# A change to a kernel

A Trainium2 kernel in raw Bass. Each change is traced through the code before it is run; then its result is given, and at the end why.

## The inputs

From the reference program:

~~~python
D_MODEL = 1024
BATCH = 1
SEQ = 256
DEPTH = 1
PLE_DIM = 256
D_FF = 2816
FFN_RES_WEIGHT = 0.5
NORM_EPS = 1e-6
Q_BLOCK = 128
MLA_HEADS = 8
MLA_NOPE = 64
MLA_ROPE = 32
MLA_QK = MLA_NOPE + MLA_ROPE
MLA_V = 64
Q_LORA = 384
KV_LORA = 256
ROPE_BASE = 10000.0
SB_HEADS = 8
SB_HEAD_DIM = 64
SB_WIDTH = SB_HEADS * SB_HEAD_DIM
MLA_WIDTH = MLA_HEADS * MLA_V
COL_CQ = Q_LORA
COL_CKV = KV_LORA
COL_KROPE = MLA_ROPE
COL_SB = 3 * SB_WIDTH
COL_GATES = 2 * D_MODEL
IN_COLS = COL_CQ + COL_CKV + COL_KROPE + COL_SB + COL_GATES
SPLITS = list(np.cumsum([COL_CQ, COL_CKV, COL_KROPE, COL_SB])[:])
CHUNK = 64
EPS = 1e-6
N_HEADS = 16
N_KV_HEADS = 4
HEAD_DIM = 64
ROPE_DIM = HEAD_DIM // 4
ROPE_THETA = 500000.0
IDX_HEADS = 8
IDX_DIM = 64
TOPK_MAX = 256
SSD_D_INNER = 2 * D_MODEL
SSD_HEAD_DIM = 64
SSD_HEADS = SSD_D_INNER // SSD_HEAD_DIM
SSD_GROUPS = 4
SSD_STATE = 128
SSD_CONV = 4
SSD_XBC = SSD_D_INNER + 2 * SSD_GROUPS * SSD_STATE
N_EXPERT_GROUPS = 4
EXPERTS_PER_GROUP = 8
def setup_inputs(seed=0):
    out = dict(first_inputs(seed))
    for name, value in second_inputs(seed + 1).items():
        if name != "x":
            out[name + "_2"] = value
    return out
def setup_inputs(seed=0):
    import zlib
    import numpy as np
    out = dict(_drawn_inputs(seed))
    spreads = {}
    factors = {'ffn1_norm': 2.852,
     'mix_norm': 2.894,
     'q_latent_norm': 5.7,
     'kv_latent_norm': 4.305,
     'q_head_norm': 6.384,
     'k_head_norm': 5.091,
     'ffn2_norm': 3.634,
     'ple_norm': 45.32,
     'q_norm_2': 41.453,
     'k_norm_2': 45.699,
     'idx_k_norm_2': 15.123,
     'conv_b_2': 3.037,
     'ssd_norm_2': 26.608,
     'b_route_group_2': 31.72,
     'b_route_expert_2': 32.536,
     'd_skip_2': 2.889,
     'ffn_norm_2': 8.0}
    for name, (base, spread) in spreads.items():
        noise = np.random.default_rng([zlib.crc32(name.encode()), seed]).standard_normal(out[name].shape)
        drawn = base * np.exp(spread * noise) if base else spread * noise
        out[name] = __import__('jax').numpy.asarray(drawn.astype(out[name].dtype))
    for name, factor in factors.items():
        out[name] = (out[name] * factor).astype(out[name].dtype)
    return out
~~~

## The kernel

This version passes the check below. Parts that the changes do not touch are left out, as marked.

~~~python
from contextlib import ExitStack
import numpy as np
import concourse.bass as bass
from concourse import mybir
ALU = mybir.AluOpType
ACT = mybir.ActivationFunctionType
F32 = mybir.dt.float32
F32R = mybir.dt.float32r
I32 = mybir.dt.int32
AX = mybir.AxisListType.X
P = 128
T = 256
NT = T // P
# ... lines 14 to 25 left out
DI, SH, SP, SG, SN = 2048, 32, 64, 4, 128
# ... lines 27 to 38 left out
C2_IK = C2_IQ + IH * HD
C2_Z = C2_IK + HD + IH
C2_XBC = C2_Z + DI
C2_DT = C2_XBC + NX * P
C2_GA = C2_DT + SH
C2_GB = C2_GA + D
NSLOT = 3
SLAB = 2048
CONST_AT = {}
def constants():
    j, i = np.arange(P)[:, None], np.arange(P)[None, :]
    wide = lambda a: np.broadcast_to(np.asarray(a, np.float64), (P, np.size(a)))
    ones, zeros = np.ones((P, P)), np.zeros((P, P))
    s = np.arange(T)[None, :]
    half = HD // 4 // 2
    inv2 = 500000.0 ** (-np.arange(half) * 2.0 / (2 * half))
    ang2 = [(np.float32(t * P + np.arange(P))[:, None] * inv2.astype(np.float32)[None, :]).astype(np.float64) for t in range(NT)]
# ... lines 56 to 61 stand in the diff
        ("causal", np.hstack([(i > j) * LOW, zeros, (i > j) * LOW])),
        ("earlier", np.hstack([(j < i) * 1.0, ones, (j < i) * 1.0])),
        ("earlier_bias", np.hstack([(j >= i) * LOW, zeros, (j >= i) * LOW])),
        ("admit", np.hstack([(s[:, :P] // KCHUNK > j // KCHUNK) * LOW, (s // KCHUNK > (j + P) // KCHUNK) * LOW])),
        ("invf", wide(10000.0 ** (-np.arange(0, ROPE, 2) / ROPE))),
        ("cos2", np.hstack([np.cos(a) for a in ang2])),
        ("sin2", np.hstack([np.sin(a) for a in ang2])),
        ("slot", wide(np.arange(P) - FAR)),
        ("group_base", wide(np.arange(EG) * EPG)),
        ("before", wide((np.arange(EPG)[None, :] < np.arange(EPG)[:, None]).ravel())),
    ]
    at = 0
    for name, a in parts:
        CONST_AT[name] = (at, a.shape[1])
        at += a.shape[1]
    return np.hstack([a for _, a in parts]).astype(np.float32)
NCONST = constants().shape[1]
# ... lines 79 to 83 left out
ROWS = [("q_head_norm", QK), ("k_head_norm", QK), ("q_norm_2", HD), ("k_norm_2", HD), ("idx_k_norm_2", HD),
        ("dt_bias_2", SH), ("a_log_2", SH), ("d_skip_2", SH), ("b_route_group_2", EG), ("b_route_expert_2", NE)]
# ... lines 86 to 143 left out
def by_partition(w):
    return np.ascontiguousarray(np.moveaxis(w.reshape(w.shape[:-2] + (w.shape[-2] // P, P, w.shape[-1])), -2, -3))
def laid_out(inputs):
    at = {name: np.asarray(inputs[name]) for name in _INS}
    cols = lambda v: v.reshape(-1, P).T
    out = {"const": constants(), "x": at["x"], "p": at["p"],
           "positions": np.ascontiguousarray(at["positions"].reshape(NT, P).T),
           "gains": np.ascontiguousarray(np.hstack([cols(at[name]) for name, _ in GAINS])),
           "rows": np.hstack([at[name].reshape(1, -1) for name, _ in ROWS])}
    flat = []
    for name, *spec in single_slabs():
        if spec:
            pieces, k0, kc = spec
            flat.append(by_partition(np.hstack([at[w][0][k0 * P:(k0 + kc) * P, lo:hi] for w, lo, hi in pieces])).ravel())
    out["slabs"] = np.concatenate(flat)
    for nm in ("ffn1", "ffn2"):
        w = at[nm + "_w_in"][0].reshape(D, 2, NF, 256)
        out[nm + "_in"] = by_partition(np.transpose(w, (2, 1, 0, 3)))
        out[nm + "_out"] = by_partition(at[nm + "_w_out"][0].reshape(NF, 256, D))
    gate, up, down = (at[w][0].reshape((NE,) + at[w].shape[-2:]) for w in ("w_gate_2", "w_up_2", "w_down_2"))
    out["moe_in"] = by_partition(np.concatenate([gate, up], axis=-1))
    out["moe_out"] = by_partition(down)
    return out
def two_blocks(nc, a, out):
    with ExitStack() as ctx:
        def sb(name, shape, dt=F32, scope=ctx):
            return scope.enter_context(nc.sbuf_tensor("sb_" + name, shape, dt))
        bank = [ctx.enter_context(nc.psum_tensor(f"bank{i}", [P, 512], F32)) for i in range(8)]
# ... lines 172 to 177 left out
        shared = [[("norm_" + k, [(nm + "_" + k, c if nm == "n1" or k not in ("hi", "lo") else NT * c) for nm in norms]) for k, c in
# ... lines 179 to 188 left out
                  [("gate_sig", [("gsig", 4), ("g2sig", 4)]),
# ... lines 190 to 194 left out
                   ("scores", [("sb_z", 8), ("seg_mm", 16)]), ("logs", [("sb_sp", 8), ("seg", 16)]),
# ... lines 196 to 207 left out
        def S(name):
            sem = place.get(name, (name, 0))[0]
            if sem not in sems:
                sems[sem] = ctx.enter_context(nc.semaphore(sem))
            return sems[sem]
        def reach(name, count):
            base = place.get(name, (name, 0))[1]
            return S(name), count + base if base else count
# ... lines 216 to 219 left out
        with ExitStack() as pa:
            Uh = sb("Uh", [P, KD, T], F32R, pa)
            Ul = sb("Ul", [P, KD, T], F32R, pa)
# ... lines 223 to 233 left out
        with ExitStack() as pa:
            sb("beside", [P, 1024], F32, pa)
            hh_last = sb("hh_last", [P, 512], F32R, pa)
            hl_last = sb("hl_last", [P, 512], F32R, pa)
# ... lines 238 to 241 left out
        def const(name, lo=0, hi=None):
            at, n = CONST_AT[name]
            return C[:, at + lo:at + (n if hi is None else hi)]
        ident = const("ident")
# ... lines 246 to 258 left out
        with ExitStack() as p1:
            with ExitStack() as pa:
                CQ = sb("CQ", [P, NT, C1_SQ], F32, pa)
                Lh = sb("Lh", [P, 5, T], F32R, pa)
                Ll = sb("Ll", [P, 5, T], F32R, pa)
# ... lines 264 to 271 left out
            OMh = sb("OMh", [P, 4, T], F32R, p1)
            OMl = sb("OMl", [P, 4, T], F32R, p1)
            OSh = sb("OSh", [P, 4, T], F32R, p1)
            OSl = sb("OSl", [P, 4, T], F32R, p1)
        with ExitStack() as p2:
            with ExitStack() as pa:
                OAh = sb("OAh", [P, 8, T], F32R, pa)
                OAl = sb("OAl", [P, 8, T], F32R, pa)
            G2 = sb("G2", [P, 16, T], F32, p2)
            ssm = sb("ssm", [P, 10, SH], F32, p2)
            with ExitStack() as pa:
                QT2 = sb("QT2", [P, H2 // 2, T], F32, pa)
                KT2 = sb("KT2", [P, KVH2, T], F32, pa)
                IQT = sb("IQT", [P, IH // 2, T], F32, pa)
                IKT = sb("IKT", [P, T], F32, pa)
                V2 = sb("V2", [P, NT, KVH2 * HD], F32, pa)
                SELB = sb("SELB", [P, 384], F32, pa)
            XS = sb("XS", [P, NT, DI], F32, p2)
            CBM = sb("CBM", [P, NT, SG, P], F32, p2)
            pad = sb("pad", [P, P], F32, p2)
            with ExitStack() as pa:
                IQ = sb("IQ", [P, NT, IH, HD], F32, pa)
                K2 = sb("K2", [P, NT, KVH2, HD], F32, pa)
                K2d = sb("K2d", [P, NT, KVH2, 2, HD], F32, pa)
                IKd = sb("IKd", [P, NT, 2, HD], F32, pa)
                IKW = sb("IKW", [P, NT, HD + IH], F32, pa)
            with ExitStack() as pa:
                XC = sb("XC", [P, NX, T], F32, pa)
                G2a = sb("G2a", [P, 8, T], F32, pa)
            with ExitStack() as pa:
                ST = sb("ST", [P, SG, 512], F32, pa)
# ... lines 303 to 308 stand in the diff
        with ExitStack() as p3:
            PICK = sb("PICK", [P, NT, EG + 1, P], F32R, p3)
            PICKT = sb("PICKT", [P, EG + 1, T], F32R, p3)
            SUh = sb("SUh", [P, KD, EG, P], F32R, p3)
            SUl = sb("SUl", [P, KD, EG, P], F32R, p3)
            CW = sb("CW", [P, (EG + 1) * EPG, 1], F32, p3)
            Yh = sb("Yh", [P, D], F32R, p3)
            Yl = sb("Yl", [P, D], F32R, p3)
            PUT = sb("PUT", [P, 4, 512], F32, p3)
            OV = sb("OV", [P, 2], I32, p3)
            with ExitStack() as pa:
                XNh = sb("XNh", [P, NT, D], F32R, pa)
            deep_xnh = sb("deep_xnh", [P, SLAB], F32, p3)
            deep_late = sb("deep_late", [P, SLAB], F32, p3)
            deep_free = sb("deep_free", [P, SLAB], F32, p3)
        Q2 = xn[:, :, :].rearrange("p t (h d) -> p t h d", d=HD)
        BA = xn[:, :, :].rearrange("p t (c n) -> p (t c) n", n=T)
# ... lines 326 to 384 left out
        def part_cols(i):
            kc, ncol = slabs[i][1:] if i not in range_of_loops else (2, SLAB // 2)
            return [slice(lo * ncol, hi * ncol) for lo, hi in parts(kc)]
# ... lines 388 to 405 left out
        def half_lo(i, h):
            if moe <= i < over:
                expert_lo(i, h)
            else:
                c = part_cols(i)[h]
                nc.vector.wait_ge(*reach("hi_done", 2 * i + h + 1))
                nc.vector.tensor_tensor(wlo[:, i % NSLOT, c], raw[:, i % NSLOT, c], whi[:, i % NSLOT, c].bitcast(F32),
                                        ALU.subtract).then_inc(S("lo_done"), 1)
        def split_lo(i, q=None):
            off = 0 if q is None else q
            for h, c in enumerate(part_cols(i)):
                nc.vector.wait_ge(*reach("hi_done", 2 * i + h + 1 + 6 * off))
                nc.vector.tensor_tensor(wlo[:, i % NSLOT, c], raw[:, i % NSLOT, c], whi[:, i % NSLOT, c].bitcast(F32),
                                        ALU.subtract).then_inc(S("lo_done"), 1)
        def expert_hi(i, h):
            c = slice(h * H, (h + 1) * H)
# ... lines 422 to 425 left out
        def expert_lo(i, h):
            c = slice(h * H, (h + 1) * H)
            dve.wait_ge(*reach("hi_done", 2 * i + h + 1))
            dve.tensor_tensor(wlo[:, i % NSLOT, c], buffers[buffer_of[i]][:, c], whi[:, i % NSLOT, c].bitcast(F32),
                              ALU.subtract).then_inc(S("lo_done"), 1)
# ... lines 431 to 454 left out
        def claim(b, sem, count):
            if owner[b] is not None:
                pe.wait_ge(*reach(owner[b][0], owner[b][1]))
            owner[b] = (sem, count)
        def mm3(o, lh, ll, rh, rl, start, stop):
            pe.matmul(o, lh, rh, start=start, stop=False, skip_group_check=True)
            pe.matmul(o, lh, rl, start=False, stop=False, skip_group_check=True)
            return pe.matmul(o, ll, rh, start=False, stop=stop, skip_group_check=True)
# ... lines 463 to 478 left out
        def by_feature(i, b, xh, xl, kc, ncol, k0=0, n0=0, n1=None, start=True, stop=True):
# ... lines 480 to 482 left out
            for k, n in chunk_order(kc, range(n0, n1), xh):
                if in_step and n == n0 and k in (0, parts(kc)[1][0]):
                    pe.wait_ge(*reach("lo_done", 2 * i + (2 if k else 1)))
                f = slice(n * P, (n + 1) * P)
# ... lines 487 to 489 left out
        def by_token(i, b, xh, xl, kc, ncol, k0=0, c0=0, c1=None, tiles=range(NT), step=256, start=True):
            wh, wl = wslab(i, kc, ncol)
            c1 = ncol if c1 is None else c1
            for k, n in chunk_order(kc, range(len(tiles)), xh):
                tk = slice(tiles[n] * P, (tiles[n] + 1) * P)
# ... lines 495 to 504 left out
        def tile_cols(t):
            return slice(t * P, (t + 1) * P)
# ... lines 507 to 519 left out
        def dve_turned(nm, t, gain, chunks=range(KD)):
            for c in chunks:
                dve.wait_ge(*reach(nm + "_hi", KD * t + c + 1))
                dve.scalar_tensor_tensor(Ul[:, c, tile_cols(t)], turn_out(nm, t, c), gcol(gain, c),
                                         Uh[:, c, tile_cols(t)].bitcast(F32), ALU.mult, ALU.subtract).then_inc(S(nm + "_lo"), 1)
# ... lines 525 to 600 left out
        def idle_turns(n, b):
            for _ in range(n):
                pe.matmul(bank[b][:, :], zero[:, 0:P], zero[:, :], start=True, stop=True, skip_group_check=True)
        def pe_ffn(nm, n):
# ... lines 605 to 616 left out
            def down(i, g, q=None, last=False):
# ... lines 618 to 621 left out
                for t in range(NT):
                    for half in range(2):
                        for k in range(2):
                            f = slice(k * T + t * P, k * T + (t + 1) * P)
                            c = slice(half * 512, (half + 1) * 512)
# ... lines 627 to 690 left out
        def pool_ffn(nm, n):
            b = slab_of[nm]
            def hidden(i, first=False, last=False):
# ... lines 694 to 699 left out
                pool.tensor_tensor(hl_[:, :], sgh[:, 1], hh_[:, :].bitcast(F32), ALU.subtract).then_inc(S(nm + "_h"), 1)
# ... lines 701 to 719 left out
        def pe_all_experts(behind_first):
# ... lines 721 to 737 left out
            def down(e):
# ... lines 739 to 745 left out
                for half in range(2):
                    c = slice(half * 512, (half + 1) * 512)
                    for k in range(2):
                        f = slice(k * P, (k + 1) * P)
# ... lines 750 to 753 left out
            def put_back(s, parts):
                for part in parts:
# ... lines 756 to 764 left out
                    c, tk, b = slice(half * 512, (half + 1) * 512), slice(t * P, (t + 1) * P), put_bank(s, part)
                    pe.matmul(bank[b][:, :], PICKT[:, s, tk], Yh[:, c], start=True, stop=False, skip_group_check=True)
                    pe.matmul(bank[b][:, :], PICKT[:, s, tk], Yl[:, c], start=False, stop=True, skip_group_check=True).then_inc(S("put"), 1)
# ... lines 768 to 830 left out
        def dve_all_experts():
# ... lines 832 to 836 left out
            def turned_lo(e):
                dve.wait_ge(*reach("moe_hh", e + 1))
                dve.tensor_tensor(hl[:, 0:T], bank[3][:, 0:T], hh[:, 0:T].bitcast(F32), ALU.subtract).then_inc(S("moe_h"), 1)
            def y_lo(s, half):
                dve.wait_ge(*reach("y_hi", 2 * s + half + 1))
                c = slice(half * 512, (half + 1) * 512)
                dve.tensor_tensor(Yl[:, c], bank[y_banks(s)[half]][:, :], Yh[:, c].bitcast(F32), ALU.subtract).then_inc(S("y_lo"), 1)
# ... lines 844 to 869 left out
            for part in range(4):
                t, half = part % 2, part // 2
                c = slice(half * 512, (half + 1) * 512)
                dve.wait_ge(*reach("put", 4 * (EG - 1) + part + 1))
                dve.tensor_tensor(X[:, t, c], X[:, t, c], bank[put_bank(EG - 1, part)][:, :], ALU.add).then_inc(S("x_add"), 1)
        def pe_experts(b, n, e0, s0, slot_set):
# ... lines 876 to 883 left out
            def down(i, E, first):
# ... lines 885 to 887 left out
                for half in range(2):
                    c = slice(half * 512, (half + 1) * 512)
                    for k in range(2):
                        f = slice(k * P, (k + 1) * P)
                        m = mm3(bank[6 + half][:, :], hh[:, f], hl[:, f], wh[:, k, c], wl[:, k, c], first and k == 0, k == 1)
                m.then_inc(S("slab_used"), 1)
            def put_back(s, parts):
                for n_, part in enumerate(parts):
# ... lines 896 to 902 left out
                    c, tk = slice(half * 512, (half + 1) * 512), slice(t * P, (t + 1) * P)
                    u = slot_set(s)
                    pe.matmul(bank[part % 3][:, :], PICKT[:, u, tk], Yh[:, c], start=True, stop=False, skip_group_check=True)
                    pe.matmul(bank[part % 3][:, :], PICKT[:, u, tk], Yl[:, c], start=False, stop=True,
                              skip_group_check=True).then_inc(S("put"), 1)
# ... lines 908 to 969 left out
        def dve_experts(b, n, e0, s0):
            def low_out(s):
                for half in range(2):
                    dve.wait_ge(*reach("y_hi", 2 * s + half + 1))
                    c = slice(half * 512, (half + 1) * 512)
                    dve.tensor_tensor(Yl[:, c], bank[6 + half][:, :], Yh[:, c].bitcast(F32), ALU.subtract).then_inc(S("y_lo"), 1)
            def body(E, g, kind):
# ... lines 977 to 991 left out
                dve.tensor_tensor(hl[:, 0:T], bank[3][:, 0:T], hh[:, 0:T].bitcast(F32), ALU.subtract).then_inc(S("moe_h"), 1)
# ... lines 993 to 1018 left out
        def act_head_squares(nm, buf, H, d, after, tiles=range(NT)):
# ... lines 1020 to 1032 left out
        def dve_head_rsqrt(nm, buf, H, d):
            dve.wait_ge(*reach(nm + "_r", 1))
            r = stat(nm, NT * H).rearrange("p (t h) -> p t h", t=NT).unsqueeze(3).to_broadcast([P, NT, H, d])
            dve.tensor_tensor(buf, buf, r, ALU.mult).then_inc(S(nm + "_scaled"), 1)
        def dve_head_gain(nm, buf, H, d, gain):
            g = pb(gain).unsqueeze(1).unsqueeze(1).to_broadcast([P, NT, H, d])
# ... lines 1039 to 1044 left out
        def dve_rope(nm, buf, H, lo, half, cos, sin):
# ... lines 1046 to 1048 left out
            c = cos.unsqueeze(2).to_broadcast([P, NT, H, half])
            s_ = sin.unsqueeze(2).to_broadcast([P, NT, H, half])
# ... lines 1051 to 1053 left out
            dve.tensor_tensor(x1, m[0], m[1], ALU.subtract).then_inc(S(nm + "_turn"), 1)
            dve.tensor_tensor(x2, m[2], m[3], ALU.add).then_inc(S(nm + "_turn"), 1)
        def pe_attention(nm, H, qt, kt, v, ready, beside):
            for i in range(-1, H + 3):
                if i + 1 < H:
# ... lines 1059 to 1062 left out
                    pe.matmul(b[:, 0:P], qt(n)[:, 0:P], kt(n)[:, 0:P], start=True, stop=True, skip_group_check=True)
                    pe.matmul(b[:, P:3 * P], qt(n)[:, P:T], kt(n), start=False, stop=True,
                              skip_group_check=True).then_inc(S(nm + "_s"), 1)
# ... lines 1066 to 1073 left out
                if i >= 3:
# ... lines 1075 to 1080 left out
                    pe.matmul(o, v(h, 0), aw[:, 3 + h % 2, 0:T], start=True, stop=False, skip_group_check=True)
                    pe.matmul(o[:, P:T], v(h, 1), aw[:, 3 + h % 2, T:3 * P], start=False, stop=True,
                              skip_group_check=True).then_inc(S(nm + "_av"), 1)
        def dve_attention(nm, H, bias, scale, outh, outl, beside):
            mx, nmx, sm, rs = (stat(f"att_{k}", 32) for k in range(4))
            for i in range(H + 5):
# ... lines 1087 to 1106 left out
                if h >= 0 and h % 2 == 1:
                    dve.wait_ge(*reach(nm + "_ohi", h // 2 + 1))
                    dve.tensor_tensor(outl[:, h // 2], bank[5 + (h // 2) % 2][:, 0:T], outh[:, h // 2].bitcast(F32),
                                      ALU.subtract).then_inc(S(nm + "_olo"), 1)
# ... lines 1111 to 1193 left out
        def _(sp):
# ... lines 1195 to 1213 left out
            for part in range(4):
                t, half = part % 2, part // 2
                c = slice(half * 512, (half + 1) * 512)
# ... lines 1217 to 1220 left out
        def _(_e):
            act.preload_act_table(ACT.Silu)
            act.dma_start(C[:, 0:P], a["const"][:, 0:P]).then_inc(S("ld_ident"), 16)
# ... lines 1224 to 1234 left out
            act.dma_start(C[:, P:], a["const"][:, P:]).then_inc(S("ld_const"), 16)
            act.dma_start(pos[:], a["positions"][:, :]).then_inc(S("ld_pos"), 16)
            act.dma_start(PB[:, :], a["rows"][0].partition_broadcast(P)).then_inc(S("ld_pb"), 16)
# ... lines 1238 to 1382 left out
            outs += [("k", 4, K2[:].rearrange("p t h d -> p t (h d)"), 256), ("v", 5, V2[:], 256),
                     ("iq0", 6, IQ[:, :, 0:4].rearrange("p t h d -> p t (h d)"), 256),
                     ("iq1", 7, IQ[:, :, 4:8].rearrange("p t h d -> p t (h d)"), 256),
                     ("ik_dt", 0, IKW[:], HD + IH), ("ik_dt", 0, ssm[:, 0:2], SH)]
            for nm, b, dst, n in outs:
                hi_upto(nm)
                used(act, nm)
                act.activation(dst, tok(b, n, HD + IH if n == SH else 0), ACT.Copy).then_inc(S("b2_ev"), 1)
# ... lines 1391 to 1396 left out
                elif n == HD + IH:
                    act.wait_ge(*reach("b2_ev", 9))
                    act_head_squares("ik", IKW[:, :, 0:HD].unsqueeze(2), 1, HD, None)
            act.wait_ge(*reach("dt_x", 1))
            act.activation(ssm[:, 2:4], ssm[:, 0:2], ACT.Abs).then_inc(S("dt_l"), 1)
            act.wait_ge(*reach("dt_l", 1))
            act.activation(ssm[:, 2:4], ssm[:, 2:4], ACT.Exp, scale=-1.0).then_inc(S("dt_l"), 1)
            act.wait_ge(*reach("dt_l", 2))
            act.activation(ssm[:, 2:4], ssm[:, 2:4], ACT.Ln, bias=1.0).then_inc(S("dt_l"), 1)
            act.activation(ssm[:, 8], pb("a_log_2"), ACT.Exp).then_inc(S("dt_l"), 1)
# ... lines 1407 to 1489 left out
            act.activation(ssm[:, 7], ssm[:, 7], ACT.Exp).then_inc(S("ee"), 1)
            act.activation(ssm[:, 9], ssm[:, 5], ACT.Exp).then_inc(S("ee"), 1)
# ... lines 1492 to 1498 left out
            for u in range(8):
                if u < 6:
                    hi_upto(f"wa{u}" if u < 4 else f"g{u}")
                for k in range(2):
                    n = 2 * u + k
                    act.wait_ge(*reach("seg", n + 1))
# ... lines 1505 to 1585 left out
        def _(_e):
# ... lines 1587 to 1591 left out
            for c in range(KD):
# ... lines 1593 to 1595 left out
                dve.scalar_tensor_tensor(Ul[:, c], bank[4 + c // 2][:, c % 2 * T:(c % 2 + 1) * T], gcol("ffn1_norm", c),
                                         Uh[:, c].bitcast(F32), ALU.mult, ALU.subtract).then_inc(S("n1_lo"), 1)
            nxt["lo"] = 1
            lo_upto("ffn1")
            def rotation_angles():
# ... lines 1601 to 1610 left out
                for t in range(NT):
                    m = dve.tensor_scalar(ang[:, t], const("invf"), posf[:, t:t + 1], None, ALU.mult)
                    link(m)
                link(dve.tensor_scalar(k, ang, float(1 / (2 * np.pi)), 12582912.0, ALU.mult, ALU.add))
                link(dve.tensor_scalar(k, k, 12582912.0, None, ALU.subtract))
                c1 = 6.28125
                c2 = float(np.float32(np.floor((2 * np.pi - c1) * 2 ** 17) / 2 ** 17))
                c3 = float(np.float32(2 * np.pi - c1 - c2))
# ... lines 1619 to 1624 left out
                link(dve.tensor_scalar(r2, r, float(np.pi / 2), None, ALU.add))
                link(dve.tensor_scalar(rope1[:, 2], r2, float(np.pi), -float(2 * np.pi), ALU.is_gt, ALU.mult))
# ... lines 1627 to 1642 left out
            for c in range(5):
                dve.wait_ge(*reach("lt_hi", min(5, c // 2 * 2 + 2)))
                gain = gcol("q_latent_norm", c) if c < 3 else gcol("kv_latent_norm", c - 3)
                dve.scalar_tensor_tensor(Ll[:, c], bank[1 + c // 2][:, c % 2 * T:(c % 2 + 1) * T], gain, Lh[:, c].bitcast(F32),
                                         ALU.mult, ALU.subtract).then_inc(S("lt_lo"), 1)
# ... lines 1648 to 1650 left out
            for i in range(8 + 6):
# ... lines 1652 to 1658 left out
                if 0 <= h < 8:
# ... lines 1660 to 1662 left out
                    dve.scalar_tensor_tensor(aw[:, 4 + h % 2], bank[h % 4][:, 0:384], 0.0, const("earlier_bias"), ALU.min,
# ... lines 1664 to 1683 left out
                if h >= 0 and h % 2 == 1:
                    dve.wait_ge(*reach("os_hi", h // 2 + 1))
                    dve.tensor_tensor(OSl[:, h // 2], bank[4 + (h // 2) % 2][:, 0:T], OSh[:, h // 2].bitcast(F32),
                                      ALU.subtract).then_inc(S("os_lo"), 1)
# ... lines 1688 to 1695 left out
            dve_attention("mla", MH, const("causal"), QK ** -0.5, OMh, OMl, gates_low)
            for q in range(4):
# ... lines 1698 to 1706 left out
                u = slice(2 * q, 2 * q + 2)
                dve.tensor_tensor(Ul[:, u].rearrange("p c n -> p (c n)"), sgh[:, q % 2], Uh[:, u].rearrange("p c n -> p (c n)").bitcast(F32),
                                  ALU.subtract).then_inc(S("mg_lo"), 1)
            dve.wait_ge(*reach("p_hi", 1))
            dve.tensor_tensor(OMl[:, 0:2].rearrange("p c n -> p (c n)"), bank[6][:, :],
                              OMh[:, 0:2].rearrange("p c n -> p (c n)").bitcast(F32), ALU.subtract).then_inc(S("p_lo"), 1)
# ... lines 1713 to 1757 left out
            cos2, sin2 = (const(n).rearrange("p (t d) -> p t d", t=NT) for n in ("cos2", "sin2"))
            ik4 = IKW[:, :, 0:HD].unsqueeze(2)
# ... lines 1760 to 1774 left out
            dve.tensor_copy(K2d[:].rearrange("p t h a d -> p (t h) a d"),
                            K2[:].rearrange("p t h d -> p (t h) d").unsqueeze(2).to_broadcast([P, NT * KVH2, 2, HD])).then_inc(S("k2d"), 1)
# ... lines 1777 to 1783 left out
            dve.tensor_tensor(ssm[:, 0:2], ssm[:, 0:2], pb("dt_bias_2").unsqueeze(1).to_broadcast([P, NT, SH]), ALU.add).then_inc(S("dt_x"), 1)
# ... lines 1785 to 1788 left out
            dve.tensor_copy(IKd[:], IKW[:, :, 0:HD].unsqueeze(2).to_broadcast([P, NT, 2, HD])).then_inc(S("ikd"), 1)
# ... lines 1790 to 1792 left out
            for h in range(IH):
                dve.wait_ge(*reach("ix_r", h + 1))
                for t, (lo, hi) in enumerate(((0, P), (P, 3 * P))):
# ... lines 1796 to 1799 left out
                    acc = const("admit") if h == 0 else SCO
# ... lines 1801 to 1812 left out
            top8 = stat("top8", 16)
            dve.wait_ge(*reach("ix_a", 2 * IH))
            for r in range(TOPK // 8):
                for t, (lo, hi) in enumerate(((0, P), (P, 3 * P))):
                    if r:
                        dve.wait_ge(*reach("topk_taken", 2 * r - 1 + t))
                    dve.max(top8[:, 8 * t:8 * t + 8], SCO[:, lo:hi]).then_inc(S("topk_max"), 1)
                for t, (lo, hi) in enumerate(((0, P), (P, 3 * P))):
                    dve.wait_ge(*reach("topk_max", 2 * r + 1 + t))
                    dve.match_replace(SCO[:, lo:hi], top8[:, 8 * t:8 * t + 8], SCO[:, lo:hi], TAKEN).then_inc(S("topk_taken"), 1)
                if r == 0:
                    for i in range(2):
                        dve.wait_ge(*reach("kt2_tr", i + 1))
                        dve.tensor_copy(KT2[:, 2 * i:2 * i + 2].rearrange("p c n -> p (c n)"), bank[kt2_bank[i]][:, :]).then_inc(S("kt2_ev"), 1)
                elif r == 1:
                    dve.wait_ge(*reach("dt_l", 4))
                    dve.scalar_tensor_tensor(ssm[:, 0:2], ssm[:, 0:2], 0.0, ssm[:, 2:4], ALU.max, ALU.add).then_inc(S("dt_d"), 1)
# ... lines 1830 to 1835 stand in the diff
                    lo_upto(("xbc1", "xbc2", "xbc3", "g0")[r // 2])
            dve.wait_ge(*reach("topk_taken", 2 * (TOPK // 8)))
            dve.tensor_scalar(SELB[:], SCO, TAKEN / 2, LOW, ALU.is_gt, ALU.mult).then_inc(S("selb"), 1)
            dve.wait_ge(*reach("selb", 1))
            mx, nmx, sm, rs = (stat(f"att_{k}", 32) for k in range(4))
            def dsa_max(h):
                dve.wait_ge(*reach("dsa_s", h + 1))
                if h >= 4:
                    dve.wait_ge(*reach("dsa_pt", h - 3))
                for t, (lo, hi) in enumerate(((0, P), (P, 3 * P))):
                    dve.tensor_tensor_reduce(out=aw[:, dsa_slot(h), lo:hi], in0=bank[h % 3][:, lo:hi], in1=SELB[:, lo:hi],
                                             scale=1.0, scalar=-3e38, op0=ALU.add, op1=ALU.max,
                                             accum_out=mx[:, 2 * h + t:2 * h + t + 1]).then_inc(S("dsa_mx"), 1)
                dve.wait_ge(*reach("dsa_mx", 2 * h + 2))
                dve.tensor_scalar(nmx[:, 2 * h:2 * h + 2], mx[:, 2 * h:2 * h + 2], -HD ** -0.5, None,
                                  ALU.mult).then_inc(S("dsa_nm"), 1)
            def dsa_sum(h):
                dve.wait_ge(*reach("dsa_exp", 2 * h + 2))
                dve.reciprocal(rs[:, 2 * h:2 * h + 2], sm[:, 2 * h:2 * h + 2]).then_inc(S("dsa_rs"), 1)
            def dsa_out_lo(q):
                dve.wait_ge(*reach("dsa_ohi", q + 1))
                dve.tensor_tensor(OAl[:, q], bank[5 + q % 2][:, 0:T], OAh[:, q].bitcast(F32), ALU.subtract).then_inc(S("dsa_olo"), 1)
            for q in range(H2 // 2 + 1):
                if q < H2 // 2:
                    dsa_max(2 * q)
                    dsa_max(2 * q + 1)
                if q >= 2:
                    dsa_out_lo(q - 2)
                if q < H2 // 2:
                    dsa_sum(2 * q)
                    dsa_sum(2 * q + 1)
                if q == 0:
                    conv(2)
                    conv(3)
                else:
                    conv(3 + q)
                lo_upto(f"xbc{4 + q}" if q < H2 // 2 else "g2")
            dsa_out_lo(H2 // 2 - 1)
            lo_upto("g3")
            dve.wait_ge(*reach("acs_mm", 1))
# ... lines 1876 to 1881 stand in the diff
                                  const("upto").unsqueeze(1).to_broadcast([P, SG, P]), ALU.mult).then_inc(S("cbm"), 1)
            dve.wait_ge(*reach("ee", 1))
            dve.tensor_tensor(ssm[:, 7], ssm[:, 7], ssm[:, 0], ALU.mult).then_inc(S("fe"), 1)
            lo_upto("wa0")
            for u in range(9):
                if u < 8:
                    t, g = divmod(u, 4)
                    if u < 6:
                        lo_upto(f"wa{u}" if u < 4 else f"g{u}")
                    for k in range(2):
                        n = 2 * u + k
                        dve.wait_ge(*reach("seg_mm", n + 1))
                        if n >= 4:
                            dve.wait_ge(*reach("y_mm", (n - 4) // 2 + 1))
                        h0 = 8 * g + 4 * k
                        for h in range(4):
                            hc = slice(h * P, (h + 1) * P)
                            last = dve.tensor_scalar(EM(n)[:, hc], bank[n % 4][:, hc], ssm[:, 4 + t, h0 + h:h0 + h + 1], 0.0,
                                                     ALU.subtract, ALU.min)
                        last.then_inc(S("seg"), 1)
                    for k in range(2):
# ... lines 1903 to 1906 left out
                        dve.tensor_tensor(e3, e3, CBM[:, t, g].unsqueeze(1).to_broadcast([P, 4, P]), ALU.mult).then_inc(S("seg_m"), 1)
                if u >= 1:
# ... lines 1909 to 1914 left out
                    if t:
# ... lines 1916 to 1918 left out
                        dve.tensor_tensor(sgh[:, 0].rearrange("p (h n) -> p h n", h=8), bank[6].rearrange("p (h n) -> p h n", h=8),
                                          ssm[:, 9, 8 * g:8 * g + 8].unsqueeze(2).to_broadcast([P, 8, 64]), ALU.mult).then_inc(S("yo"), 1)
# ... lines 1921 to 1937 left out
            for j in range(8):
                dve.wait_ge(*reach("yt_hi", 2 * j + 2))
                for c in range(2):
                    dve.scalar_tensor_tensor(YTl[:, 2 * j + c], bank[j % 4][:, c * T:(c + 1) * T], gcol("ssd_norm_2", 2 * j + c),
                                             YTh[:, 2 * j + c].bitcast(F32), ALU.mult, ALU.subtract).then_inc(S("yt_lo"), 1)
            for q in range(4):
# ... lines 1944 to 1952 left out
                u = slice(2 * q, 2 * q + 2)
                dve.tensor_tensor(Ul[:, u].rearrange("p c n -> p (c n)"), sgh[:, q % 2], Uh[:, u].rearrange("p c n -> p (c n)").bitcast(F32),
                                  ALU.subtract).then_inc(S("m2_lo"), 1)
# ... lines 1956 to 1964 left out
            bc = lambda v, axis, shape: v.unsqueeze(axis).to_broadcast(shape)
# ... lines 1966 to 1970 left out
            dve.tensor_tensor(gexp, gl, bc(gmax, 2, [P, NT, EG]), ALU.subtract).then_inc(S("r_gl"), 1)
            def ranks(nm, v, n):
                a_, b_ = (rt(nm + x, NT * n * n).rearrange("p (t i j) -> p t i j", t=NT, i=n) for x in "ab")
                vj, vi = bc(v, 2, [P, NT, n, n]), bc(v, 3, [P, NT, n, n])
                before = const("before").rearrange("p (i j) -> p i j", i=EPG)[:, 0:n, 0:n]
# ... lines 1976 to 1991 left out
            dve.tensor_tensor(XNl[:, 0], xn[:, 0], XNh[:, 0].bitcast(F32), ALU.subtract).then_inc(S("xn_lo"), 1)
            dve.wait_ge(*reach("xn_hi", 2))
            dve.tensor_tensor(XNl[:, 1], xn[:, 1], XNh[:, 1].bitcast(F32), ALU.subtract).then_inc(S("xn_lo"), 1)
# ... lines 1995 to 1998 left out
            for t in range(NT):
                for g in range(EG):
                    dve.tensor_scalar(PICK[:, t, g], const("slot"), key[:, EG * t + g:EG * t + g + 1], None,
                                      ALU.is_equal).then_inc(S("pick"), 1)
# ... lines 2003 to 2007 left out
            for c in range(KD):
                dve.wait_ge(*reach("su_hi", c + 1))
                dve.scalar_tensor_tensor(SUl[:, c].rearrange("p g n -> p (g n)"), bank[su_bank[c]][:, :], gcol("ffn_norm_2", c),
                                         SUh[:, c].rearrange("p g n -> p (g n)").bitcast(F32), ALU.mult,
                                         ALU.subtract).then_inc(S("su_lo"), 1)
            v01, picks = rt("v01", 4), []
            for k in range(2):
                pk = rt(f"pick{k}", 16).rearrange("p (t e) -> p t e", t=NT)
# ... lines 2016 to 2020 left out
            dve.tensor_tensor(rt("d", 2), v01[:, 2:4], v01[:, 0:2], ALU.subtract).then_inc(S("r_d"), 1)
# ... lines 2022 to 2024 left out
            for t in range(NT):
                dve.tensor_scalar(PICK[:, t, EG], const("slot"), rt("rank", NT)[:, t:t + 1], None, ALU.is_equal).then_inc(S("pick"), 1)
            big, ov = rt("big", 2 * EG), rt("ov", 2)
            rlink(dve.tensor_scalar(big[:, 0:EG], bank[2][:, NT * EG:(NT + 1) * EG], float(P), None, ALU.is_gt))
            rlink(dve.tensor_tensor(big[:, EG:], big[:, 0:EG], const("group_base"), ALU.mult))
# ... lines 2030 to 2047 left out
            with dve.If(flag != 0):
                for t in range(NT):
                    dve.wait_ge(*reach("xn_hi", NT + t + 1))
                    dve.tensor_tensor(XNl[:, t], xn[:, t], XNh[:, t].bitcast(F32), ALU.subtract).then_inc(S("xn_lo"), 1)
                for c in range(KD):
                    dve.wait_ge(*reach("su_hi", KD + c // 4 * 4 + 4))
                    dve.scalar_tensor_tensor(SUl[:, c, 0], bank[4 + c // 4][:, c % 4 * P:(c % 4 + 1) * P], gcol("ffn_norm_2", c),
                                             SUh[:, c, 0].bitcast(F32), ALU.mult, ALU.subtract).then_inc(S("su_lo"), 1)
# ... lines 2056 to 2059 left out
        def _(_e):
# ... lines 2061 to 2067 left out
            pool.tensor_copy(K1[:, :, :, NOPE:QK], CQ[:, :, QL + KVL:C1_SQ].unsqueeze(2).to_broadcast([P, NT, MH, ROPE])).then_inc(S("krope"), 1)
# ... lines 2069 to 2072 left out
            for i in range(8):
                pool.wait_ge(*reach("sb_sp", i + 1))
                pool.tensor_tensor(aw[:, 2 + i % 2], aw[:, 2 + i % 2], const("earlier"), ALU.mult).then_inc(S("sb_spm"), 1)
# ... lines 2076 to 2089 left out
            per_head = lambda v: v.unsqueeze(2).to_broadcast([P, 8, SP])
            for u in range(8):
                t, g = divmod(u, 4)
                hs = slice(8 * g, 8 * g + 8)
# ... lines 2094 to 2098 left out
                pool.tensor_tensor(Xd[:, u % 2].rearrange("p (h d) -> p h d", h=8), x3, per_head(ssm[:, t, hs]), ALU.mult).then_inc(S("xd"), 1)
                if t == 0:
                    if u:
                        pool.wait_ge(*reach("st_mm", u))
                    pool.tensor_tensor(Xe[:].rearrange("p (h d) -> p h d", h=8), x3, per_head(ssm[:, 7, hs]), ALU.mult).then_inc(S("xe"), 1)
# ... lines 2104 to 2111 left out
            for h in range(2):
                c = slice(h * H, (h + 1) * H)
                pool.wait_ge(*reach("lo_done", 2 * (moe + 1) + h))
                pool.wait_ge(*reach("hi_done", 2 * (moe + 1) + h + 1))
                pool.tensor_tensor(wlo[:, (moe + 1) % NSLOT, c], buffers[buffer_of[moe + 1]][:, c],
                                   whi[:, (moe + 1) % NSLOT, c].bitcast(F32), ALU.subtract).then_inc(S("lo_done"), 1)
# ... lines 2118 to 2123 left out
        def _(_e):
# ... lines 2125 to 2173 left out
            def gate_half(g, n):
# ... lines 2175 to 2179 left out
                f = slice(n * P, (n + 1) * P)
# ... lines 2181 to 2194 left out
            for i in range(8 + 4):
                if i < 8:
                    claim(i % 4, "sb_m", i + 1)
                    rows, c = slice(64 * (i % 2), 64 * (i % 2) + 64), i // 2
                    pe.matmul(bank[i % 4][:, 0:T], skT[rows, c, 0:P], sqT[rows, c, :], start=True, stop=True, skip_group_check=True)
                    pe.matmul(bank[i % 4][:, T:3 * P], skT[rows, c, P:T], sqT[rows, c, P:T], start=False, stop=True,
                              skip_group_check=True).then_inc(S("sb_z"), 1)
# ... lines 2202 to 2204 left out
                if 0 <= h < 8:
                    pe.wait_ge(*reach("sb_spm", h + 1))
                    b, sp_ = bank[h % 4], aw[:, 2 + h % 2]
                    pe.matmul(b[:, 0:T], const("neg_from"), sp_[:, 0:T], start=False, stop=True, skip_group_check=True)
                    pe.matmul(b[:, P:T], const("neg_ones"), sp_[:, T:3 * P], start=False, stop=True, skip_group_check=True)
                    pe.matmul(b[:, T:3 * P], const("neg_from"), sp_[:, T:3 * P], start=False, stop=True,
                              skip_group_check=True).then_inc(S("sb_t"), 1)
                h = i - 4
                if h >= 0:
# ... lines 2214 to 2218 left out
                    f = slice(h * 64, (h + 1) * 64)
                    pe.matmul(o, sv[:, 0, f], w_[:, 0:T], start=True, stop=False, skip_group_check=True)
                    pe.matmul(o[:, P:T], sv[:, 1, f], w_[:, T:3 * P], start=False, stop=True, skip_group_check=True).then_inc(S("sb_av"), 1)
# ... lines 2222 to 2301 left out
            for h in range(IH):
                b, rows = ix_bank[h % 4], slice(64 * (h % 2), 64 * (h % 2) + 64)
                claim(b, "ix_r", h + 1)
                q_, k_ = IQT[rows, h // 2], IKT[rows, :]
                pe.matmul(bank[b][:, 0:P], q_[:, 0:P], k_[:, 0:P], start=True, stop=True, skip_group_check=True)
                pe.matmul(bank[b][:, P:3 * P], q_[:, P:T], k_, start=False, stop=True, skip_group_check=True).then_inc(S("ix_s"), 1)
# ... lines 2308 to 2322 left out
            half = lambda h: slice(64 * (h % 2), 64 * (h % 2) + 64)
            def dsa_scores(n):
                claim(n % 3, "dsa_mx", 2 * n + 2)
                b, q_, k_ = bank[n % 3], QT2[half(n), n // 2], KT2[half(n), n // 4]
                pe.matmul(b[:, 0:P], q_[:, 0:P], k_[:, 0:P], start=True, stop=True, skip_group_check=True)
                pe.matmul(b[:, P:3 * P], q_[:, P:T], k_, start=False, stop=True, skip_group_check=True).then_inc(S("dsa_s"), 1)
# ... lines 2329 to 2334 left out
            def dsa_values(h):
# ... lines 2336 to 2338 left out
                pe.wait_ge(*reach("dsa_ptc", h + 1))
                o, f = bank[b][half(h), 0:T], slice(h // 4 * HD, (h // 4 + 1) * HD)
                pe.matmul(o, V2[:, 0, f], aw[:, 3 + h % 2, 0:T], start=True, stop=False, skip_group_check=True)
                pe.matmul(o[:, P:T], V2[:, 1, f], aw[:, 3 + h % 2, T:3 * P], start=False, stop=True,
                          skip_group_check=True).then_inc(S("dsa_av"), 1)
            for q in range(H2 // 2 + 1):
                if q < H2 // 2:
                    dsa_scores(2 * q)
                    dsa_scores(2 * q + 1)
                if q:
                    dsa_turn(2 * q - 2)
                    dsa_turn(2 * q - 1)
                if q < H2 // 2:
                    xbc(4 + q)
                else:
                    gate2(2)
                if q:
# ... lines 2356 to 2367 stand in the diff
                tk_ = slice(t * P, (t + 1) * P)
                for g in range(SG):
                    last = pe.matmul(bank[6 + t][:, g * P:(g + 1) * P], XC[:, 16 + g, tk_], XC[:, 20 + g, tk_], start=g == 0,
                                     stop=True, skip_group_check=True)
                last.then_inc(S("cb_mm"), 1)
            for j in range(8):
                pe.wait_ge(*reach("xc", 3 + j // 2))
                claim(j % 4, "xs_ev", j + 1)
                for t in range(NT):
                    for c in range(2):
                        last = pe.transpose(bank[j % 4][:, t * T + c * P:t * T + (c + 1) * P], XC[:, 2 * j + c, t * P:(t + 1) * P], ident)
                last.then_inc(S("xs_tr"), 1)
            claim(4, "bt_ev", 1)
            for g in range(SG):
                last = pe.transpose(bank[4][:, g * P:(g + 1) * P], XC[:, 16 + g, 0:P], ident)
            last.then_inc(S("bt_tr"), 1)
# ... lines 2384 to 2397 stand in the diff
                        pe.wait_ge(*reach("xe", g + 1))
                        pe.matmul(bank[6][:, :], BTM[:, g], Xe[:], start=True, stop=True, skip_group_check=True).then_inc(S("st_mm"), 1)
                    if u < 6:
                        pe.wait_ge(*reach("dsa_olo", 8))
                        s_ = need(f"wa{u}" if u < 4 else f"g{u}")
                        claim(7, "side_ev", u + 1)
                        src = (OAh, OAl) if u < 4 else (Uh, Ul)
                        by_feature(s_, 7, *src, KD, 256).then_inc(S("slab_used"), 1)
                if u >= 1:
                    v = u - 1
                    t, g = divmod(v, 4)
                    if t:
                        claim(6, "yo", g + 1)
                        pe.wait_ge(*reach("st_ev", 4))
                        pe.matmul(bank[6][:, :], XC[:, 20 + g, P:T], ST[:, g], start=True, stop=True, skip_group_check=True)
                    claim(4 + v % 2, "y", v + 1 if t == 0 else 4 + 2 * g + 1)
                    pe.wait_ge(*reach("seg_m", 2 * v + 2))
                    pe.wait_ge(*reach("xd", v + 1))
                    for h in range(8):
                        last = pe.matmul(bank[4 + v % 2][:, h * SP:(h + 1) * SP], EM(2 * v + h // 4)[:, h % 4 * P:(h % 4 + 1) * P],
                                         Xd[:, v % 2, h * SP:(h + 1) * SP], start=h == 0, stop=True, skip_group_check=True)
# ... lines 2419 to 2459 left out
            ahead = const("earlier", 0, P)
            for n, (cols, w_, t) in enumerate(((0, ahead, 0), (1, const("ones"), 0), (1, ahead, 1), (2, const("ones"), 0),
                                               (2, const("ones"), 1))):
                last = pe.matmul(bank[2][:, cols * EG:(cols + 1) * EG], w_, oh[t], start=n == 0, stop=True, skip_group_check=True)
            last.then_inc(S("rank_mm"), 1)
            idle_turns(10, 1)
            pe.wait_ge(*reach("pick", NT * EG))
            pe.wait_ge(*reach("xn_lo", NT))
            for c in range(KD):
                claim(su_bank[c], "su_lo", c + 1)
                for t in range(NT):
                    for k, x_ in enumerate((XNh, XNl)):
                        last = pe.matmul(bank[su_bank[c]][:, :], x_[:, t, c * P:(c + 1) * P], PICK[:, t, 0:EG].rearrange("p g n -> p (g n)"),
                                         start=t + k == 0, stop=t + k == 2, skip_group_check=True)
                last.then_inc(S("su_mm"), 1)
            def weights_and_places():
                pe.wait_ge(*reach("pick", NT * (EG + 1)))
# ... lines 2477 to 2484 left out
                for g in range(EG + 1):
                    for t in range(NT):
                        last = pe.matmul(bank[2][:, g * EPG:(g + 1) * EPG], PICK[:, t, g].bitcast(F32), rt("pick0", 16)[:, t * EPG:(t + 1) * EPG],
                                         start=g == 0 and t == 0, stop=t == 1, skip_group_check=True)
# ... lines 2489 to 2491 left out
            with pe.If(flag != 0):
                pe.wait_ge(*reach("xn_lo", 2 * NT))
                for c in range(KD):
                    for t in range(NT):
                        for k, x_ in enumerate((XNh, XNl)):
                            last = pe.matmul(bank[4 + c // 4][:, c % 4 * P:(c % 4 + 1) * P], x_[:, t, c * P:(c + 1) * P], PICK[:, t, EG],
                                             start=c % 4 + t + k == 0, stop=t + k == 2, skip_group_check=True)
# ... lines 2499 to 2508 left out
def kernel(**inputs):
# ... lines 2510 to 2512 left out
    arrays = {"in_" + name: np.ascontiguousarray(v) for name, v in laid_out(inputs).items()}
# ... lines 2514 to 2521 left out
~~~

## The check

Each version is built for the chip and then run in the instruction-level simulator with its race detector on. The run must end, and the outputs must be finite and agree with the reference within bounds. A version can fail by a data race, a semaphore race, a deadlock, NaN or inf, wrong values, a read of memory that it has not written, or a refusal by the build. The simulator fills memory that was never written with NaN and refuses most reads of bytes that still belong to an earlier tile. The race detector takes semaphore waits and drains, with what follows from them, as order. Queue order serves between TensorE's matmuls and transposes, except in the row-tile case below; on another engine it does not order a compute instruction's write after an earlier compute instruction's read, whatever the distance. It also counts as data races, when nothing orders them, two engines on one PSUM bank and 32-partition quadrant, reads included; two matmuls from different row tiles of one tiling mode into one bank and quadrant; and two Pool instructions in which different Q7 cores both read or both write the same 16 partitions, the cores being counted from each operand's start partition. A wait on an engine's compute instruction covers its earlier compute instructions. Most reads of SBUF or PSUM bytes last written under another tensor's name are refused, padding included.

## Change 1, to the kernel above

~~~diff
--- before.py
+++ after.py
@@ -56,6 +56,7 @@
     parts = [
         ("ident", np.eye(P)),
         ("upto", (j <= i) * 1.0),
+        ("pick", (np.arange(P)[:, None] % SH == np.arange(SH)[None, :]) * 1.0),
         ("neg_from", (j >= i) * -1.0),
         ("neg_ones", -ones),
         ("ones", ones),
@@ -303,6 +304,9 @@
                 Xd = sb("Xd", [P, 2, 512], F32, pa)
                 Xe = sb("Xe", [P, 512], F32, pa)
                 BTM = sb("BTM", [P, SG, SN], F32, pa)
+                CST = sb("CST", [P, T], F32R, pa)
+                PICKR = sb("PICKR", [P, SH], F32R, pa)
+                DTR = sb("DTR", [P, NT, P // SH, SH], F32, pa)
             with ExitStack() as pa:
                 YTh = sb("YTh", [P, DI // P, T], F32R, pa)
                 YTl = sb("YTl", [P, DI // P, T], F32R, pa)
@@ -1830,6 +1834,8 @@
                     dve.wait_ge(*reach("dt_d", 1))
                     dve.scalar_tensor_tensor(ssm[:, 2:4], ssm[:, 0:2], -1.0, ssm[:, 8:9].to_broadcast([P, NT, SH]), ALU.mult,
                                              ALU.mult).then_inc(S("dt_d"), 1)
+                    dve.wait_ge(*reach("dt_d", 2))
+                    dve.tensor_copy(DTR[:], ssm[:, 2:4].unsqueeze(2).to_broadcast([P, NT, P // SH, SH])).then_inc(S("dt_d"), 1)
                 if r % 2 == 0:
                     if r >= 4:
                         conv(r // 2 - 2)
@@ -1876,6 +1882,12 @@
             dve.tensor_copy(ssm[:, 4:7].rearrange("p a h -> p (a h)"), bank[5][:, 0:3 * SH]).then_inc(S("acs"), 1)
             dve.wait_ge(*reach("acs", 1))
             dve.tensor_tensor(ssm[:, 7], ssm[:, 6], ssm[:, 4], ALU.subtract).then_inc(S("acs"), 1)
+            dve.tensor_copy(PICKR[:], const("pick")).then_inc(S("cst"), 1)
+            dve.wait_ge(*reach("cst_mm", 1))
+            dve.tensor_copy(CST[:], bank[4][:, 0:T]).then_inc(S("cst"), 1)
+            dve.wait_ge(*reach("cst", 2))
+            for r in (SH, 3 * SH):
+                dve.tensor_tensor(CST[r:r + SH, :], bank[4][r:r + SH, 0:T], CST[r:r + SH, :].bitcast(F32), ALU.subtract).then_inc(S("cst"), 1)
             for t in range(NT):
                 dve.wait_ge(*reach("cb_mm", t + 1))
                 dve.tensor_tensor(CBM[:, t], bank[(6, 7)[t]].rearrange("p (g n) -> p g n", g=SG),
@@ -2356,12 +2368,17 @@
                     dsa_values(2 * q - 2)
                     dsa_values(2 * q - 1)
             gate2(3)
-            pe.wait_ge(*reach("dt_d", 2))
+            pe.wait_ge(*reach("dt_d", 3))
             claim(5, "acs", 1)
             pe.matmul(bank[5][:, 0:SH], const("upto"), ssm[:, 2], start=True, stop=True, skip_group_check=True)
             pe.matmul(bank[5][:, SH:2 * SH], const("upto"), ssm[:, 3], start=False, stop=True, skip_group_check=True)
             pe.matmul(bank[5][:, 2 * SH:3 * SH], const("ones"), ssm[:, 2], start=False, stop=True,
                       skip_group_check=True).then_inc(S("acs_mm"), 1)
+            claim(4, "cst", 4)
+            for t in range(NT):
+                last = pe.matmul(bank[4][:, t * P:(t + 1) * P], DTR[:, t].rearrange("p a h -> p (a h)"), const("upto"),
+                                 start=t == 0, stop=True, skip_group_check=True)
+            last.then_inc(S("cst_mm"), 1)
             pe.wait_ge(*reach("xc", 2))
             for t in range(NT):
                 claim(6 + t, "cbm", t + 1)
@@ -2384,14 +2401,17 @@
             for u in range(9):
                 if u < 8:
                     t, g = divmod(u, 4)
+                    if u == 0:
+                        pe.wait_ge(*reach("cst", 4))
                     for k in range(2):
-                        n = 2 * u + k
-                        claim(n % 4, "seg", n + 1)
-                        for h in range(4):
-                            col = ssm[:, 2 + t, 8 * g + 4 * k + h:8 * g + 4 * k + h + 1].to_broadcast([P, P])
-                            last = pe.matmul(bank[n % 4][:, h * P:(h + 1) * P], col, const("upto"), start=h == 0, stop=True,
-                                             skip_group_check=True)
-                        last.then_inc(S("seg_mm"), 1)
+                        claim((2 * u + k) % 4, "seg", 2 * u + k + 1)
+                    for h in range(4):
+                        for k in range(2):
+                            rows, hd = slice(64 * k, 64 * k + 64), 8 * g + 4 * k + h
+                            last = pe.matmul(bank[(2 * u + k) % 4][:, h * P:(h + 1) * P], PICKR[rows, hd:hd + 1].to_broadcast([64, P]),
+                                             CST[rows, t * P:(t + 1) * P], start=h == 0, stop=True, skip_group_check=True)
+                            if h == 3:
+                                last.then_inc(S("seg_mm"), 1)
                     if t == 0:
                         claim(6, "st_ev", g + 1)
                         pe.wait_ge(*reach("bt_ev", 1))
~~~

### Trace

1. The diff, hunk by hunk.
   - `constants()`: adds "pick", 32 columns, 128 B more in `C`.
   - Allocation: `CST` (F32R), `PICKR` (F32R), `DTR` (F32) are appended after `BTM` in the `ST` scope.
   - DVE, top-k round 1: `DTR` is written from `ssm[:, 2:4]`; `dt_d` goes to 3.
   - DVE after `acs`: writes `PICKR`, `CST`, and two 32-row subtracts on `CST`; reads bank 4; semaphores `cst`, `cst_mm`.
   - PE: waits `dt_d` 3, claims bank 4, two matmuls from `DTR`.
   - PE `seg_mm` loop: 64-row F32R matmuls from `PICKR` and `CST` into banks 0 to 3, both claims first.

2. Constants. "pick" is `p % 32 == h`, shape [128, 32]. `CONST_AT` and `NCONST` are computed from the list, so later constants move consistently. This closes.

3. Arithmetic. `DTR[:, t]` flattened has column a*32+h, so bank 4 row a*32+h holds the cumulative sum of head h along the tile. `CST` takes the rounded value on all 128 rows. For r = 32 and 96 the subtract leaves the remainder in rows 32–63 and 96–127. Rows 0–63 with `PICKR[0:64, hd]` select rows hd and hd+32, which is high plus low; rows 64–127 do the same. The old product gave the same sum on every output row, so the values would be right if the operands hold their data.

4. Counts of `cst`: `PICKR` 1, copy 2, subtracts 3 and 4. `claim(4, "cst", 4)` and the PE wait for 4 match. `dt_d`: 1, 2, then 3 by the copy behind its own wait for 2; PE waits 3. `seg_mm` gains two per u, 16 in all, matching `("seg_mm", 16)`. The counts close.

5. Could `seg_mm` be met by the wrong row tile? At u = 0, k = 0 and then k = 1 increment at h = 3. The Trainium skill's TensorE page says matmuls complete in program order, and a wait on an engine's compute instruction covers its earlier compute instructions. DVE waits n+1 and then reads bank n%4, so this closes.

6. Row tiles on one bank: k = 0 writes banks 0 and 2, k = 1 writes banks 1 and 3. At u = 0 they are 0/1, at u = 1 2/3, at u = 2 0/1 again after the `seg` claims, at u = 7 2/3. Two row tiles never meet in one bank. `start=h == 0` clears each bank once and h = 1 to 3 overwrite clear columns. In bank 4, t = 0 starts and t = 1 overwrites clear columns. This closes.

7. Deadlock? PE at u = 2 claims for `seg` 1 and 2 (u = 0), which DVE issues without needing `y_mm`. DVE at u = 2 needs `y_mm` 1, issued by PE at u = 1. At u = 7 DVE needs `y_mm` 6, from v = 5 at PE's u = 6. The later `claim(4, "bt_ev", 1)` waits `cst` 4, which needs only `acs_mm` and `cst_mm`, both issued earlier. The earlier owner of bank 4 is in left-out lines. No cycle in the printed ones.

8. Where do the new tensors lie? Each `with ExitStack() as pa` closes before the next opens, so successive scopes reuse the same bytes. The passing code confirms it: `QT2` 8192 + `KT2` 4096 + `IQT` 4096 + `IKT` 1024 + `V2` 2048 + `SELB` 1536 = 20992 B. `XS` 16384 + `CBM` 4096 + `pad` 512 = 20992 B. The `pad` exists to end exactly where that scope ended. The `IQ`, `XC`, `ST` and `YTh` scopes then all begin at one base, Z.

9. Offsets from Z, per partition. `XC` has NX = 24 chunks of T*4 = 1024 B: 0 to 24576, then `G2a`. In the `ST` scope:
   - `ST` 0–8192, `Xd` 8192–12288, `Xe` 12288–14336, `BTM` 14336–16384;
   - `CST` 16384–17408, `PICKR` 17408–17536, `DTR` 17536–18560.

   The old four end at 16384, exactly `XC` chunks 0 to 15, which the eight `xs_tr` groups consume first. The new three go further: `CST` is `XC[:, 16]`, `PICKR` and most of `DTR` are `XC[:, 17]`, and the last 128 B of `DTR` are the start of `XC[:, 18]`.

10. Are chunks 16 to 18 dead by then? No: `pe.matmul(bank[6 + t]..., XC[:, 16 + g, tk_], XC[:, 20 + g, tk_]` reads chunks 16–23, and `pe.transpose(bank[4]..., XC[:, 16 + g, 0:P], ident)` reads 16–19 later still. Space itself is no trouble: 18560 B is below the 32768 B of the `XC` scope.

11. `DTR` in time. DVE writes it in top-k round 1, before `conv(0)` in round 4, `conv(1)` in round 6, and `conv(2)`, `conv(3)` at q = 0 of the attention loop. PE's `pe.wait_ge(*reach("xc", 2))` before the chunk 16–23 matmuls, with `xc` 3 onward for chunks 0–15, says that chunks 16–23 are finished first. The writes of chunks 17 and 18 cover `DTR`'s bytes. The body of `conv` is left out, so the engine that finishes each chunk is not visible.

12. PE then reads `DTR[:, t]` after `gate2(3)`, long after those convolutions. `dt_d` 3 says only that the copy once ran; it does not protect the bytes from `XC`. The read therefore meets bytes last written under the name `XC`, which the check refuses. Could the `XC` stores instead all come after this read? Eight further attention turns lie between `conv(3)` and `cst_mm`, so that is unlikely; in that case the store would be unordered with the read, a data race.

13. A second fault lies behind it. DVE writes `CST` after `cst_mm` only, while PE goes on to `cb_mm` with `XC[:, 16]`. DVE waits `cb_mm` only later, at `dve.wait_ge(*reach("cb_mm", t + 1))`. The `PICKR` copy waits not even for `cst_mm`. Those are unordered write and read of the same bytes. The `bt_tr` transposes wait `cst` 4 through bank 4 and then read `XC[:, 16]` and `XC[:, 17]` under another name with certainty.

14. Operand legality. The 64-row operands start at partitions 0 and 64 on both sides. The subtracts start at 32 and 96 in both PSUM and SBUF, with one SBUF tensor input. `PICKR`'s zero column step was used on `ssm` in fp32; whether float32r changes that the Trainium skill does not say. Two new semaphores are added, and the total is left out.

15. Weighing. Arithmetic, counts, banks and waits hold; the placement does not. The earliest met fault is the `DTR` read in `cst_mm`, after the convolutions have put B's chunks 17 and 18 over it. It comes before the `CST`/`cb_mm` race on the PE queue. The forecast is a refused read of bytes that hold another tensor's data, with a data race on the same bytes as the alternative.

Verdict before the run: it reads memory that it has not written, or goes out of bounds (chance of passing: 4 in 100).

### Result

The version failed with a data race.

~~~text
RaceCondition: Single-core race (core 0)
READ(sb_DTR) without proper synchronization with prior op WRITE(sb_XC) which is Activation instruction #623, but this READ is only synchronized with Activation instructions through #614.
Prior Instruction I-2290 : ACT Activation wait:S[conv]>=72 out=[dt.float32@sb_XC_set+4096:[[6144, 128], [1, 1024]]] in=[dt.float32@sb_XC_set+4096:[[6144, 128], [1, 1024]], 0, 1, 0] func=ActivationFunctionType.Silu  update:S[xc]++1
Current Instruction I-10829 :  PE Matmult wait:S[attn_ptc]>=24 out=[dt.float32@bank4_set:[[512, 128], [1, 128]]] in=[dt.float32@sb_C_set+128:[[2452, 128], [1, 128]], dt.float32@sb_DTR_set:[[256, 128], [1, 128]]] start_tensor_calc=True stop_tensor_calc=True tile_size=(128, 128) tile_position=(0, 0) 
~~~

## Trying a fix

Steps 9 and 12 found this, the race as the alternative. Activation #623 (I-2290) writes 1024 `sb_XC` elements from 4096, chunks 16 to 19, which cover `DTR`. PE I-10829 reads `sb_DTR` ordered only through Activation #614. `CST` and `PICKR` (step 13) need private bytes too.

~~~diff
--- before.py
+++ after.py
@@ -300,4 +300,7 @@
                 XC = sb("XC", [P, NX, T], F32, pa)
                 G2a = sb("G2a", [P, 8, T], F32, pa)
+                CST = sb("CST", [P, T], F32R, pa)
+                PICKR = sb("PICKR", [P, SH], F32R, pa)
+                DTR = sb("DTR", [P, NT, P // SH, SH], F32, pa)
             with ExitStack() as pa:
                 ST = sb("ST", [P, SG, 512], F32, pa)
@@ -305,7 +308,4 @@
                 Xe = sb("Xe", [P, 512], F32, pa)
                 BTM = sb("BTM", [P, SG, SN], F32, pa)
-                CST = sb("CST", [P, T], F32R, pa)
-                PICKR = sb("PICKR", [P, SH], F32R, pa)
-                DTR = sb("DTR", [P, NT, P // SH, SH], F32, pa)
             with ExitStack() as pa:
                 YTh = sb("YTh", [P, DI // P, T], F32R, pa)
~~~

Behind `G2a` the three tensors start 32768 B past the common base, where the `YTh` scope also ends, so no `p2` tensor shares their bytes. They reach 73600 B into `p2`; `p3` already needs about 84000 B. They fall inside `deep_late`, which also covers the end of `YTl`, so its load likely waits long enough. The remaining risks are that load, block 1's left-out tensors and the float32r operands. Chance of passing: 77 in 100.

The patched version passed the check.

The run confirms that the three tensors behind `G2a` clear both the blamed read and the check's other tests, float32r operands included; no chip run was made. The patch cures the fault and adds no wait. It gives up 2176 B per partition past the shared scopes. The run tested the three moves together. The forecast guessed at the left-out `deep_late` load and block 1's tensors; the pass shows no fault there.

## Why change 1 failed

The deciding rule is the check's: accesses by two different engines count as ordered only through semaphore waits and drains, with what follows from them. PE's `pe.wait_ge(*reach("xc", 2))` stands only after the new matmuls. Before the change they did not exist, and `ST` to `BTM` ended below chunk 16. An earlier `xc` wait alone would leave `DTR` overwritten (not run).

A chip would be harmed too, by the code alone: the `bt_tr` transposes wait `cst` 4 through `claim(4, "bt_ev", 1)`, then read `XC[:, 16 + g, 0:P]`, where `CST` has already been written.

The trace in hindsight. Step 12 went wrong. It found the shared bytes but treated a race as possible only if "the `XC` stores instead all come after this read", and called that unlikely because "Eight further attention turns lie between". Elapsed work was taken for order. A store that ran earlier is just as unordered without a wait.

The printed code pointed to this: the waits printed directly before the `cst_mm` matmuls, after `gate2(3)`, are on `dt_d` and, through the claims, on earlier bank owners. Step 11 said the engine finishing each chunk was not visible; the `xc` count that PE had not yet awaited was enough to ask the question. Waits in left-out lines could still have ordered PE after the store; the message shows that they did not, since they reach only Activation #614. Step 15 then ranked a refused read above the race. The foreign bytes are real, but the race was reported first.

Step 13's further faults, `CST` and `PICKR` over chunks 16 and 17, do not exist in the patched version.

To carry over. When new tensors join a scope whose bytes another scope reuses, compare byte ranges with that scope's tensors and their last readers. For each overlap, the last use of what one tensor holds there must come before the other's next write, and waits, or an order that the check accepts, must establish this; work in between is not order. Where the two tensors need the shared bytes at the same time, no wait helps and they need separate bytes.
